# A change to a kernel

A Trainium2 kernel in raw Bass. Each change is traced through the code before it is run; then its result is given, and at the end why.

## The inputs

From the reference program:

~~~python
D_MODEL = 1024
BATCH = 1
SEQ = 512
DEPTH = 2
GRID_W = 64
CTX_LEN = 256
HEAD_DIM = 64
N_Q_HEADS = 8
N_KV_HEADS = 2
GQA_GROUP = N_Q_HEADS // N_KV_HEADS
ROPE_THETA = 10000.0
Q_BLOCK = 128
DN_HEADS = 4
DN_HEAD_DIM = 64
CONV_K = 5
HG_HEADS = 4
HG_HEAD_DIM = 64
CHUNK = 64
N_EXPERTS = 16
D_EXPERT = 1408
CAPACITY_FACTOR = 2
MOD_INIT = 0.5
ATTN_Q_W = N_Q_HEADS * HEAD_DIM
ATTN_KV_W = N_KV_HEADS * HEAD_DIM
DN_W = DN_HEADS * DN_HEAD_DIM
HG_W = HG_HEADS * HG_HEAD_DIM
IN_COLS = ATTN_Q_W + 2 * ATTN_KV_W + 4 * DN_W + 4 * DN_HEADS + 5 * HG_W
kernel_name = 'hybrid_prefix_dit_trunk'
_drawn_inputs = setup_inputs
def setup_inputs(seed: int = 0) -> dict:
    key = jax.random.key(seed)
    ks = jax.random.split(key, 20)
    f32 = jnp.float32
    def nrm(k, shape, scale):
        return jax.random.normal(k, shape, f32) * scale
    dt = jnp.exp(jax.random.uniform(ks[12], (DEPTH, 2, DN_HEADS), f32, math.log(1e-3), math.log(1e-1)))
    return {
        'x': nrm(ks[0], (BATCH, SEQ, D_MODEL), 1.0),
        'c': nrm(ks[1], (BATCH, D_MODEL), 1.0),
        'ctx': nrm(ks[2], (BATCH, CTX_LEN, D_MODEL), 1.0),
        'c_ctx': nrm(ks[3], (D_MODEL,), 1.0),
        'w_mod': nrm(ks[4], (DEPTH, D_MODEL, 6 * D_MODEL), MOD_INIT * D_MODEL ** -0.5),
        'b_mod': nrm(ks[5], (DEPTH, 6 * D_MODEL), 0.01),
        'w_in': nrm(ks[6], (DEPTH, D_MODEL, IN_COLS), D_MODEL ** -0.5),
        'w_out': nrm(ks[7], (DEPTH, D_MODEL, D_MODEL), D_MODEL ** -0.5),
        'attn_q_norm': 1.0 + nrm(ks[8], (DEPTH, HEAD_DIM), 0.1),
        'attn_k_norm': 1.0 + nrm(ks[9], (DEPTH, HEAD_DIM), 0.1),
        'dn_conv': nrm(ks[10], (DEPTH, CONV_K, 3 * DN_W), CONV_K ** -0.5),
        'dn_a_log': jnp.log(jax.random.uniform(ks[11], (DEPTH, 2, DN_HEADS), f32, 1.0, 16.0)),
        'dn_dt_bias': dt + jnp.log(-jnp.expm1(-dt)),
        'dn_norm': 1.0 + nrm(ks[13], (DEPTH, DN_HEAD_DIM), 0.1),
        'hg_lower_bounds': nrm(ks[14], (DEPTH, 2, HG_W), 0.1),
        'hg_norm': 1.0 + nrm(ks[15], (DEPTH, HG_HEAD_DIM), 0.1),
        'moe_router': nrm(ks[16], (DEPTH, D_MODEL, N_EXPERTS), D_MODEL ** -0.5),
        'moe_w_gate': nrm(ks[17], (DEPTH, N_EXPERTS, D_MODEL, D_EXPERT), D_MODEL ** -0.5),
        'moe_w_up': nrm(ks[18], (DEPTH, N_EXPERTS, D_MODEL, D_EXPERT), D_MODEL ** -0.5),
        'moe_w_down': nrm(ks[19], (DEPTH, N_EXPERTS, D_EXPERT, D_MODEL), D_EXPERT ** -0.5),
    }
def setup_inputs(seed=0):
    import zlib
    import numpy as np
    out = dict(_drawn_inputs(seed))
    spreads = {}
    factors = {'ctx': 2.798,
     'b_mod': 4.637,
     'attn_q_norm': 8.0,
     'attn_k_norm': 8.0,
     'dn_norm': 3.743,
     'hg_lower_bounds': 8.0,
     'hg_norm': 3.715}
    for name, (base, spread) in spreads.items():
        noise = np.random.default_rng([zlib.crc32(name.encode()), seed]).standard_normal(out[name].shape)
        drawn = base * np.exp(spread * noise) if base else spread * noise
        out[name] = jnp.asarray(drawn.astype(out[name].dtype))
    for name, factor in factors.items():
        out[name] = (out[name] * factor).astype(out[name].dtype)
    return out
~~~

## The kernel

This version passes the check below. Parts that the changes do not touch are left out, as marked.

~~~python
from contextlib import ExitStack
import concourse.bass as bass
from concourse import mybir
import numpy as np
F32 = mybir.dt.float32
F32R = mybir.dt.float32r
I32 = mybir.dt.int32
U32 = mybir.dt.uint32
ACT = mybir.ActivationFunctionType
ALU = mybir.AluOpType
AX = mybir.AxisListType.X
P = 128
DEPTH, D = 2, 1024
CTX, LAT = 256, 512
TOK = CTX + LAT
NT, NT_CTX, NT_LAT = TOK // P, CTX // P, LAT // P
KT = D // P
# ... lines 18 to 26 left out
NE, FF = 16, 1408
# ... lines 28 to 33 left out
GROUPS = [(0, 512, "T"), (512, 256, "T"), (768, 384, "C"), (1152, 384, "C"),
          (1536, 272, "T"), (1808, 512, "C"), (2320, 256, "C"), (2576, 512, "T")]
N_MOD = 6 * D // 512
N_IN = 7 + 7 * DEPTH
N_FIRST = 5
# ... lines 39 to 44 stand in the diff
PAIRS = 8
LEAD = 2
DOWN_GROUPS = [(0, 2), (2, 4), (4, 6), (6, 7), (7, 8), (8, 9), (9, 10), (10, 11)]
def out_tiles(layer):
    return range(NT_CTX if layer == DEPTH - 1 else 0, NT)
def out_from(layer):
    return out_tiles(layer)[0]
CONST = {}
def _layout():
    at = 0
    for name, n in (("ident", 128), ("lvl0", 7 * 64), ("lvl1", 7 * 64), ("strict0", 128), ("strict1", 128),
                    ("incl0", 128), ("incl1", 128), ("chunkind", 256), ("causal0", 64), ("causal1", 64),
                    ("ident64", 64), ("cc", 256), ("ss", 256)):
        CONST[name] = (at, n)
        at += n
    return at
N_CONST = _layout()
def constants():
# ... lines 63 to 68 left out
    def put(name, a):
        at, n = CONST[name]
# ... lines 71 to 104 left out
        self.sem, self.per_layer = sem, per_layer
    def n(self, layer, count):
        return layer * self.per_layer + count
def trunk_program(nc, t):
    ctx = ExitStack()
    with ctx:
        def sb(name, shape, dt=F32):
            return ctx.enter_context(nc.sbuf_tensor(name, shape, dt))
        def sem(name, per_layer=0):
            return Signal(ctx.enter_context(nc.semaphore(name)), per_layer)
        const = sb("const", [P, N_CONST])
        rowsT = sb("rowsT", [P, 84])
        condT = sb("condT", [P, 2 * KT])
        small = sb("small", [P, DEPTH, 4 * HD + 16])
        modC = sb("modC", [P, 4, KT, 2])
        gates = sb("gates", [2, 2, D])
# ... lines 121 to 129 left out
        rsum = sb("rsum", [P, 48])
# ... lines 131 to 156 left out
        ps = ctx.enter_context(nc.psum_tensor("ps", [P, 8, 512], F32))
        def view(at, *dims):
            n = int(np.prod(dims))
            assert at + n <= ARENA
            v = arena[:, at:at + n]
            if len(dims) == 1:
                return v
            names = "abcde"[:len(dims)]
            return v.rearrange(f"p ({' '.join(names)}) -> p {' '.join(names)}", **dict(zip(names, dims)))
        def cst(name):
            at, n = CONST[name]
            return const[:, at:at + n]
        rows = view(42000, P)[0:84, :]
        ident = cst("ident")
        lvl = [cst(f"lvl{d}").rearrange("p (l t) -> p l t", l=7) for d in range(2)]
        lvl_i = [cst(f"lvl{d}").bitcast(I32).rearrange("p (l t) -> p l t", l=7) for d in range(2)]
        hT = view(0, KT, TOK)
        wst = [view(6144 + 4096 * i, KT, 512) for i in range(WRING)]
# ... lines 175 to 179 left out
        hgt = view(29840, NT, 512)
        ycat = view(32912, NT, D)
        modrow = view(18944, 6144)
# ... lines 183 to 188 stand in the diff
        qkT = view(18944, 5, TOK)
        prob = [view(3840 + TOK * i, TOK) for i in range(2)]
        probT = [view(5376 + TOK * i, TOK) for i in range(2)]
# ... lines 192 to 229 left out
        down_lo = share("down_lo", 11264, FT, D)
        hi = [share(f"hi{i}", at, 2 * FF) for i, at in enumerate((31616, 34432, X_AT, X_AT + 2 * FF))]
        hT2 = view(11264, KT, TOK)
        xn2 = view(22528, NT, D)
# ... lines 234 to 239 left out
        xtok = view(22528, D)
        sg = view(24576, FF)
        xe = view(30208, KT, CAP)
        ye = view(39360, D)
        gateM = view(42592, D)
        xsplit3 = [share(f"xsplit3_{i}", at, KT, 2, CAP) for i, at in enumerate((28672, 25984))]
        hTm = share("hTm", 37248, FT, CAP)
        hTm_lo = share("hTm_lo", 38304, FT, CAP)
        xsplit2 = [share(f"xsplit2_{i}", at, KT, 2, CAP_L) for i, at in enumerate((28672, 23552))]
        hsplit = share("hsplit", 37248, FT, 2, CAP_L)
        up_c = sg
        gate_c = view(25984, FF)
        y_low = view(25984, D)
# ... lines 253 to 258 stand in the diff
        s_rowsT = sem("s_rowsT")
        s_cond = sem("s_cond")
        s_setup = sem("s_setup")
        wload = [sem(f"wload{i}") for i in range(WRING)]
        wfree = sem("wfree", LOADS)
        bmod = sem("bmod", 32)
        mload = [sem(f"mload{i}", 16 * N_MOD // MRING) for i in range(MRING)]
# ... lines 266 to 271 stand in the diff
        act_rs = sem("act_rs", 2)
        normed = sem("normed", 12)
        normT = sem("normT", 16)
        hT_a = sem("hT_a", 8)
# ... lines 276 to 319 left out
        step = sem("step", 22)
# ... lines 321 to 324 left out
        outv = sem("outv", 12)
# ... lines 326 to 369 left out
        scat = sem("scat", 16 * NE)
# ... lines 371 to 406 left out
        def link(ins):
            counts["dve"] += 1
            ins.then_inc(dve_step.sem, 1)
            nc.vector.wait_ge(dve_step.sem, counts["dve"])
# ... lines 411 to 416 left out
        def staged(eng, layer, g):
            n = layer * LOADS + g
            eng.wait_ge(wload[n % WRING].sem, 16 * (n // WRING + 1))
            return wst[n % WRING]
        def proj_units(layer):
            for g, (c0, n, kind) in enumerate(GROUPS):
                if kind == "T":
                    for i in range(NT):
                        cols = (0, n)
                        if i < out_from(layer):
                            if g == 0:
                                continue
                            cols = {4: (256, 272), 7: (0, 256)}.get(g, cols)
                        yield g, kind, i, 0, cols
                else:
                    for c in range(n // P):
                        for seg in range(2):
                            if seg == 0 and out_from(layer) and g in (2, 5) and c < 2:
                                continue
                            yield g, kind, c, seg, (0, (CTX, LAT)[seg])
        def unit_at(layer, g):
            return sum(u[0] < g for u in proj_units(layer))
        def sync_program(sp):
# ... lines 440 to 446 stand in the diff
                        for r in range(2):
                            sp.dma_start(modrow[r:r + 1, :], t["b_mod"][layer:layer + 1, :]).then_inc(bmod.sem, 16)
                    sp.dma_start(mst[g % MRING], t["w_mod"][layer][:, g * 512:(g + 1) * 512]
# ... lines 450 to 459 stand in the diff
                        .then_inc(wload[k % WRING].sem, 16)
                sp_experts(sp, layer)
            sp.wait_ge(x_out.sem, x_out.n(DEPTH - 1, 16))
            sp.wait_ge(scat.sem, scat.n(DEPTH - 1, 16 * NE))
        def scalar_program(act):
# ... lines 465 to 472 left out
            for layer in range(DEPTH):
                for j, name in enumerate(("attn_q_norm", "attn_k_norm", "dn_norm", "hg_norm")):
                    ins.append((small[:, layer, j * HD:(j + 1) * HD], t[name][layer].partition_broadcast(P)))
                for j, name in enumerate(("dn_a_log", "dn_dt_bias")):
# ... lines 477 to 483 left out
            nc.scalar.activation(condT[:, :], ps[:, 7, 68:84], ACT.Silu).then_inc(s_cond.sem, 1)
            nc.scalar.activation(rowsT[:, :], ps[:, 7, 0:84], ACT.Copy).then_inc(s_cond.sem, 1)
# ... lines 486 to 498 left out
        def act_norm(act, layer, which):
            act.wait_ge(s_in.sem, 16 * (N_IN - N_FIRST))
            if which == 0 and layer:
                act.wait_ge(scat.sem, scat.n(layer - 1, 16 * NE))
# ... lines 503 to 522 left out
            for f in range(0, KT, 2):
                act.wait_ge(normT.sem, normT.n(layer, 8 * which + f + 1))
                if f == 0:
                    act.wait_ge(modcol.sem, modcol.n(layer, 1))
                b = 2 * (f % 3)
                for v, (bank, c0, n) in enumerate(((b + 1, CTX, LAT), (b, 0, CTX))):
                    ins = nc.scalar.activation((hT if which == 0 else hT2)[:, f, c0:c0 + n], ps[:, bank, 0:n], ACT.Identity,
                                               scale=modC[:, 2 * which + 1, f, v:v + 1],
                                               bias=modC[:, 2 * which, f, v:v + 1])
# ... lines 532 to 534 left out
        def act_proj(act, layer):
            turn_at = unit_at(layer, 7)
            for u, (g, kind, a, seg, (n0, n)) in enumerate(proj_units(layer)):
# ... lines 538 to 568 left out
                if u >= turn_at and u < turn_at + 5:
# ... lines 570 to 572 left out
                    nc.scalar.activation(qkT[:, p, c1:512], ps[:, 6, c1:512], ACT.Copy)
                    nc.scalar.activation(qkT[:, p, 512:768], ps[:, 7, 0:256], ACT.Copy).then_inc(qktev.sem, 1)
        def tensor_program(pe):
            pe.wait_ge(s_first.sem, 16 * N_FIRST)
            nc.tensor.transpose(ps[:, 7, 0:84], rows[:, :], ident[0:84, 0:84]).then_inc(s_rowsT.sem, 1)
            pe.wait_ge(s_cond.sem, 1)
            for layer in range(DEPTH):
# ... lines 580 to 582 left out
                pe_attention(pe, layer)
                pe_deltanet(pe, layer)
                pe_hgrn(pe, layer)
                pe_out(pe, layer)
# ... lines 587 to 592 stand in the diff
                w = mst[g % MRING]
                if g >= 2:
                    pe.wait_ge(modadd.sem, modadd.n(layer, g - 1))
                for f in range(KT):
                    ins = nc.tensor.matmul(ps[0:2, g % 2, :], lhsT=cT[:, f, :], rhs=w[:, f, :],
                                           start=(f == 0), stop=(f == KT - 1))
                ins.then_inc(modmm.sem, 1)
            pe.wait_ge(modadd.sem, modadd.n(layer, N_MOD))
            for m, part in enumerate((0, 1, 3, 4)):
                for f in range(KT):
                    c0 = part * D + f * P
                    at = 2 * (m * KT + f)
                    ins = nc.tensor.transpose(ps[:, 6, at:at + 2], modrow[0:2, c0:c0 + P], ident[0:2, 0:2])
            ins.then_inc(modT.sem, 1)
        def pe_norm(pe, layer, which):
            for f in range(KT):
# ... lines 609 to 614 left out
                for i in range(NT):
                    bank, c0 = (b, i * P) if i < NT_CTX else (b + 1, (i - NT_CTX) * P)
# ... lines 617 to 655 left out
        def vector_program(dve):
# ... lines 657 to 660 left out
            nc.vector.tensor_copy(selM[:, CAP_L:CAP], ident[0:2, 1:2].broadcast_to([2, CAP_C]))
# ... lines 662 to 667 left out
            link(nc.vector.tensor_tensor(lbw[:, 3, :], lbw[:, 1, :], lbw[:, 2, :], ALU.add))
# ... lines 669 to 671 left out
            link(nc.vector.tensor_tensor(lbw[:, 5, :], lbw[:, 4, :], lbw[:, 5, :], ALU.add))
            nc.vector.tensor_tensor(lbT[:, 0, :], lbw[:, 4, :], lbw[:, 4, :], ALU.subtract)
            link(nc.vector.tensor_tensor(lbT[:, 1, :], lbw[:, 5, :], lbw[:, 4, :], ALU.subtract))
            nc.vector.tensor_scalar(omlT[:, :, :], lbT[:, :, :], -1.0, 1.0, ALU.mult, ALU.add)
            for layer in range(DEPTH):
# ... lines 677 to 679 left out
                dve_deltanet(dve, layer)
                dve_hgrn(dve, layer)
                dve_out(dve, layer)
# ... lines 683 to 688 stand in the diff
                row = modrow[0:2, g * 512:(g + 1) * 512]
                part = g // 2
                if part in (2, 5):
                    dst = gates[:, part // 3, (g % 2) * 512:(g % 2) * 512 + 512]
                else:
                    dst = row
                nc.vector.tensor_tensor(dst, ps[0:2, g % 2, :], row, ALU.add).then_inc(modadd.sem, 1)
            dve.wait_ge(modT.sem, modT.n(layer, 1))
            for m in range(4):
                src = ps[:, 6, 16 * m:16 * m + 16].rearrange("p (f v) -> p f v", v=2)
                ins = nc.vector.tensor_scalar(modC[:, m, :, :], src, float(m % 2), None, ALU.add)
            ins.then_inc(modcol.sem, 1)
        def dve_norm(dve, layer, which):
            dve.wait_ge(sumsq.sem, sumsq.n(layer, 6 * which + 6))
            nc.vector.tensor_scalar(ss2[:, 0:NT], ss[:, 0:NT], 1.0 / D, EPS, ALU.mult, ALU.add) \
# ... lines 704 to 708 left out
            dve.wait_ge(modcol.sem, modcol.n(layer, 1))
            for f in range(1, KT, 2):
                dve.wait_ge(normT.sem, normT.n(layer, 8 * which + f + 1))
                b = 2 * (f % 3)
                for v, (bank, c0, n) in enumerate(((b + 1, CTX, LAT), (b, 0, CTX))):
                    ins = nc.vector.tensor_scalar((hT if which == 0 else hT2)[:, f, c0:c0 + n], ps[:, bank, 0:n],
                                                  modC[:, 2 * which + 1, f, v:v + 1],
                                                  modC[:, 2 * which, f, v:v + 1], ALU.mult, ALU.add)
                ins.then_inc(hT_v.sem, 1)
        def attn_units(layer):
            return NQ * len(out_tiles(layer))
        def attn_pairs(layer):
            return attn_units(layer) // 2
        def attn_pair(layer, n):
            qt, j = divmod(n, 4)
            qt = (qt + NT_CTX) % NT
            return qt, j, (NT_CTX if qt < NT_CTX else NT)
# ... lines 726 to 731 stand in the diff
            sqh = sq.rearrange("p (i h d) -> p i h d", h=10, d=HD)
            qh = qk.rearrange("p i (h d) -> p i h d", d=HD)
            ssh, ss2h, rsh = (v[:, 0:60].rearrange("p (i h) -> p i h", h=10) for v in (ss, ss2, rs))
# ... lines 735 to 737 left out
            for a, b, h0 in parts:
                link(nc.vector.tensor_tensor(sqh[:, a:b, h0:], qh[:, a:b, h0:], qh[:, a:b, h0:], ALU.mult))
                link(nc.vector.tensor_reduce(ssh[:, a:b, h0:], sqh[:, a:b, h0:], AX, ALU.add))
            nc.vector.tensor_scalar(ss2[:, 0:60], ss[:, 0:60], 1.0 / HD, EPS, ALU.mult, ALU.add) \
# ... lines 742 to 744 left out
            for a, b, h0 in parts:
                link(nc.vector.tensor_tensor(qh[:, a:b, h0:], qh[:, a:b, h0:],
                                             rsh[:, a:b, h0:].unsqueeze(3).broadcast_to([P, b - a, 10 - h0, HD]),
                                             ALU.mult))
            for i in range(NT):
                if i >= i0:
                    src = qk[:, i, 0:512].rearrange("p (k j d) -> p k j d", k=2, d=HD)
                    dst = qn[:, i, 0:512].rearrange("p (j k d) -> p k j d", k=2, d=HD)
                    w = small[:, layer, 0:HD].unsqueeze(1).unsqueeze(1).broadcast_to([P, 2, 4, HD])
# ... lines 754 to 827 left out
        def act_attention(act, layer):
            def exps(n):
                nk = attn_pair(layer, n)[2]
                for kv in range(2):
# ... lines 832 to 835 left out
                    nc.scalar.activation(prob[kv][:, 0:nk * P],
                                         ps[:, b:b + 2, :].rearrange("p b n -> p (b n)")[:, 0:nk * P], ACT.Exp,
                                         bias=nmax[:, u:u + 1], accum_out=rsum[:, u:u + 1]).then_inc(expd.sem, 1)
# ... lines 839 to 850 left out
        def pe_attention(pe, layer):
# ... lines 852 to 854 left out
            def scores(n):
# ... lines 856 to 858 left out
                for n0 in range(0, nk * P, 512):
                    w = min(512, nk * P - n0)
                    for kv in range(2):
                        part = slice(kv * HD, (kv + 1) * HD)
# ... lines 863 to 901 left out
        def dve_deltanet(dve, layer):
# ... lines 903 to 924 left out
            nc.vector.tensor_scalar(ss2[:, 0:48], ss[:, 0:48], EPS, None, ALU.add).then_inc(dn_ss.sem, 1)
# ... lines 926 to 934 left out
            for d in range(2):
                base = 6 * d
# ... lines 937 to 948 left out
                for i in range(NT):
                    link(nc.vector.tensor_tensor(Dm[:, i], Dm[:, i], mask_bc(causal), ALU.mult))
                    dve.wait_ge(gram.sem, gram.n(layer, base + i + 1))
                    for hb in range(2):
                        bank = 2 * (i % 3) + hb
# ... lines 954 to 963 left out
                for level in range(LEVELS):
                    m = mask_bc(lvl[d][:, level, :])
                    first = 36 * d + 6 * level
                    for i in range(NT):
                        if level == 0:
                            dve.wait_ge(pairs.sem, pairs.n(layer, base + i + 1))
# ... lines 970 to 994 left out
                for i in range(NT):
                    dve.wait_ge(gmm.sem, gmm.n(layer, base + i + 1))
# ... lines 997 to 1009 left out
                dve.wait_ge(gev_a.sem, gev_a.n(layer, base + 6))
                for n in range(NCH - 1):
                    dve.wait_ge(step.sem, step.n(layer, 11 * d + n + 1))
                    nc.vector.tensor_tensor(S[:, seq[n + 1], :, :],
                                            ps[:, 4 + n % 2, 0:128].rearrange("p (b v) -> p b v", b=2),
                                            Uc[:, seq[n], :, :], ALU.add).then_inc(stepv.sem, 1)
                outs = list(out_tiles(layer))
                base_o = len(outs) * d
                def fresh_values(i):
                    dve.wait_ge(zmm.sem, zmm.n(layer, base_o + outs.index(i) + 1))
                    for hb in range(2):
                        bank = 2 * (i % 2) + hb
# ... lines 1022 to 1032 left out
                def outputs(i):
# ... lines 1034 to 1037 left out
                    if d == 0:
                        nc.vector.tensor_tensor(yd, ot, src, ALU.add).then_inc(outv.sem, 1)
                    else:
                        link(nc.vector.tensor_tensor(ot, ot, src, ALU.add))
                        nc.vector.tensor_tensor(yd, yd, ot, ALU.add).then_inc(outv.sem, 1)
# ... lines 1043 to 1047 left out
                dve.wait_ge(outv.sem, outv.n(layer, base_o + len(outs)))
# ... lines 1049 to 1072 left out
        def act_deltanet(act, layer):
# ... lines 1074 to 1079 left out
            nc.scalar.activation(gb[:, :, :], gb[:, :, :], ACT.Ln, bias=1.0).then_inc(gate_a.sem, 1)
            for i in range(NT):
# ... lines 1082 to 1085 left out
                nc.scalar.activation(dt[:, i, 512:768], ps[:, b + 1, 0:256], ACT.Copy).then_inc(dtev.sem, 1)
# ... lines 1087 to 1097 left out
            for d in range(2):
                base = 6 * d
                if d == 1:
                    act.wait_ge(outv.sem, outv.n(layer, len(out_tiles(layer))))
                for i in range(NT):
                    act.wait_ge(decay.sem, decay.n(layer, base + i + 1))
# ... lines 1104 to 1106 left out
                nc.scalar.activation(vke[:, :, :, 0:HD], dt[:, :, 512:768].rearrange("p i (h d) -> p i h d", d=HD),
                                     ACT.Copy).then_inc(vke_v.sem, 1)
                for level in range(1, LEVELS):
                    for i in range(NT):
                        act.wait_ge(umm.sem, umm.n(layer, 36 * d + 6 * level + i + 1))
                        if level == 1:
                            act.wait_ge(pairs.sem, pairs.n(layer, base + 6))
                        if level > 1:
                            act.wait_ge(trm.sem, trm.n(layer, 30 * d + 6 * (level - 2) + i + 1))
                        nc.scalar.activation(Um[:, i], ps[:, 6 + i % 2, 0:256].rearrange("p (h t) -> p h t", h=4),
                                             ACT.Copy).then_inc(uev.sem, 1)
                for i in range(NT):
                    act.wait_ge(ymm.sem, ymm.n(layer, base + i + 1))
                    nc.scalar.activation(ysol[:, i].rearrange("p h t -> p (h t)"), ps[:, i, :], ACT.Copy) \
                        .then_inc(yev.sem, 1)
                for i in range(NT):
                    act.wait_ge(gmm.sem, gmm.n(layer, base + i + 1))
                    act.wait_ge(gev_v.sem, gev_v.n(layer, base + i + 1))
                    for par in range(2):
                        bank = 2 * (i % 2) + par
# ... lines 1127 to 1131 left out
        def pe_deltanet(pe, layer):
# ... lines 1133 to 1152 left out
            for d in range(2):
                base = 6 * d
                if d == 1:
                    pe.wait_ge(outv.sem, outv.n(layer, len(out_tiles(layer))))
                strict, incl = cst(f"strict{d}"), cst(f"incl{d}")
                ind = cst("chunkind").rearrange("p (c m) -> p c m", c=2)
                for i in range(NT):
                    pe.wait_ge(gbr.sem, gbr.n(layer, base + i + 1))
# ... lines 1161 to 1168 left out
                for i in range(NT):
                    if i >= 3:
                        pe.wait_ge(pairs.sem, pairs.n(layer, base + i - 2))
# ... lines 1172 to 1187 left out
                for level in range(LEVELS):
# ... lines 1189 to 1195 left out
                    for i in range(NT):
                        pe.wait_ge(nl.sem, nl.n(layer, first + i + 1))
                        if level == 0:
                            if i == 0:
                                pe.wait_ge(pairs.sem, pairs.n(layer, base + 6))
# ... lines 1201 to 1221 left out
                pe.wait_ge(yev.sem, yev.n(layer, base + 6))
                for i in range(NT):
                    if i >= 2:
                        pe.wait_ge(gev_a.sem, gev_a.n(layer, base + i - 1))
# ... lines 1226 to 1242 left out
                pe.wait_ge(gev_a.sem, gev_a.n(layer, base + 6))
                seq = order(d)
                for n in range(NCH - 1):
# ... lines 1246 to 1251 left out
                    ins.then_inc(step.sem, 1)
# ... lines 1253 to 1255 left out
                def apply_values(i):
                    n = outs.index(i)
                    pe.wait_ge(vnw.sem, vnw.n(layer, base_o + n + 1))
                    if n >= 2:
                        pe.wait_ge(outv.sem, outv.n(layer, base_o + n - 1))
# ... lines 1261 to 1279 left out
        def dve_hgrn(dve, layer):
            i0, c0 = out_from(layer), 2 * out_from(layer)
            for d in range(2):
# ... lines 1283 to 1361 left out
                for n in range(NCH - 1):
                    for pair in range(2):
                        ins = nc.vector.scalar_tensor_tensor(Sh[:, seq[n + 1], pair, :], Sh[:, seq[n], pair, :],
                                                             ec[:, pair, seq[n]:seq[n] + 1], Uh[:, seq[n], pair, :],
                                                             ALU.mult, ALU.add)
# ... lines 1367 to 1369 left out
                outs = list(out_tiles(layer))
                for n, i in enumerate(outs):
                    dve.wait_ge(hout.sem, hout.n(layer, len(outs) * d + n + 1))
                    y = ycat[:, i, 768:1024]
                    for hb in range(2):
# ... lines 1375 to 1378 left out
                        else:
                            ins = nc.vector.tensor_tensor(dst, dst, src, ALU.add)
                    link(ins)
                    nc.vector.tensor_tensor(y, y, ps[:, 4 + i % 2, 0:256], ALU.add).then_inc(houtv.sem, 1)
                dve.wait_ge(houtv.sem, houtv.n(layer, len(outs) * (d + 1)))
            dve_squares(dve, layer, 1, 768)
            dve_gated(dve, layer, 1, 768, hgt[:, :, 256:512])
            nc.vector.memset(ss[:, 60:61], 0.0).then_inc(mixed.sem, 1)
        def act_hgrn(act, layer):
            for d in range(2):
                f = hgc[:, 2 + 2 * d:4 + 2 * d, :]
                if d == 1:
                    act.wait_ge(houtv.sem, houtv.n(layer, len(out_tiles(layer))))
                else:
                    act.wait_ge(outv.sem, outv.n(layer, 2 * len(out_tiles(layer))))
                act.wait_ge(f_v.sem, f_v.n(layer, 4))
                for j in range(2):
                    ins = nc.scalar.activation(gpad[:, j, :, 1:CHUNK + 1],
# ... lines 1397 to 1402 stand in the diff
                    nc.scalar.activation(z, z, ACT.Exp).then_inc(zexp.sem, 1)
                act.wait_ge(er_v.sem, er_v.n(layer, d + 1))
                exps(0)
                for j in range(2):
                    nc.scalar.activation(ED[:, j].rearrange("p (c t) -> p c t", c=NCH), Cc[:, j, :, off:off + CHUNK],
                                         ACT.Exp)
                nc.scalar.activation(ec[:, :, :], Cc[:, :, :, CHUNK:CHUNK + 1].rearrange("p j c o -> p j (c o)"), ACT.Exp)
# ... lines 1410 to 1415 stand in the diff
                for i in range(NT):
                    act.wait_ge(umh.sem, umh.n(layer, 6 * d + i + 1))
                    for par in range(2):
                        ins = nc.scalar.activation(Uh[:, 2 * i + par, :, :],
                                                   ps[:, 2 * (i % 2) + par, 0:128].rearrange("p (b t) -> p b t", b=2),
# ... lines 1421 to 1426 stand in the diff
                for n in range(14):
                    level, j = divmod(n, 2)
                    if n < 12:
                        pe.wait_ge(zmul.sem, zmul.n(layer, 12 * d + n + 1))
                    if n >= 3:
                        pe.wait_ge(hpred.sem, hpred.n(layer, 14 * d + n - 2))
                    for hb in range(2):
                        for c in range(2 * out_from(layer), NCH):
                            sl = slice(c * CHUNK, (c + 1) * CHUNK)
                            if n < 12:
                                a = b = Z[n % 4][HB[hb], sl]
                            else:
                                a, b = kk[HB[hb], j, sl], hgc[HB[hb], j, sl]
# ... lines 1440 to 1445 stand in the diff
                for i in range(NT):
                    if i >= 2:
                        pe.wait_ge(ketev.sem, ketev.n(layer, 6 * d + i - 1))
                    for j in range(2):
                        ins = nc.tensor.transpose(ps[:, 6 + i % 2, j * P:(j + 1) * P], kd[:, j, i * P:(i + 1) * P], ident)
# ... lines 1451 to 1464 left out
                outs = list(out_tiles(layer))
                for n, i in enumerate(outs):
# ... lines 1467 to 1511 left out
        def act_out(act, layer):
            for f in range(6):
# ... lines 1514 to 1517 left out
                nc.scalar.activation(yT[:, f, 512:768], ps[:, b + 1, 0:256], ACT.Copy).then_inc(yt_a.sem, 1)
# ... lines 1519 to 1523 left out
        def dve_out(dve, layer):
# ... lines 1525 to 1532 left out
            for u in range(2 * len(outs)):
# ... lines 1534 to 1540 left out
                nc.vector.tensor_tensor(xs, xs, otmp2[u % 2], ALU.add).then_inc(wov.sem, 1)
        def sp_experts(sp, layer):
            wg, wu, wd = t["moe_w_gate"], t["moe_w_up"], t["moe_w_down"]
            def gate_up(e, k):
                if not isinstance(e, int) or e > 0:
                    sp.wait_ge(used.sem, e * USES + used.n(layer, k - 3 if k >= 6 else k - 11))
                    sp.sem_inc(gu_free.sem, 1)
                elif k >= 4:
                    sp.wait_ge(used.sem, used.n(layer, k - 3))
                for part in range(2):
                    m, row = divmod(2 * k + part, KT)
                    src = (wg, wu)[m][layer, bass.ds(e, 1), row * P:(row + 1) * P, :].rearrange("e p n -> p (e n)")
                    sp.dma_start(gu[k % 4][:, part * FF:(part + 1) * FF], src).then_inc(guld[k % 4].sem, 16)
            def downs(e, n):
                r0, r1 = 4 * n, min(4 * n + 4, FT)
                if not isinstance(e, int) or e > 0:
                    last = max(d for d, (a, _) in enumerate(DOWN_GROUPS) if a < r1)
                    sp.wait_ge(used.sem, e * USES + used.n(layer, LEAD + PAIRS + last + 1 - USES))
                    sp.sem_inc(down_free.sem, 1)
                src = wd[layer, bass.ds(e, 1), r0 * P:r1 * P, :].rearrange("e (r p) n -> p (e r) n", p=P)
                sp.dma_start(down[:, r0:r1, :], src).then_inc(dld[n].sem, 16)
            sp.wait_ge(wov.sem, wov.n(layer, 2 * len(out_tiles(layer))))
            for k in range(4):
                gate_up(0, k)
            sp.wait_ge(logit.sem, logit.n(layer, 1))
# ... lines 1566 to 1611 left out
        def pe_experts(pe, layer):
# ... lines 1613 to 1639 left out
            def turn_x(e):
                pe.wait_ge(gath.sem, e * 16 + gath.n(layer, 16))
                pe.sem_inc(landed.sem, 1)
                for f in range(KT):
                    bank, c0 = (7, f * rows_e) if folded(layer) else (6 + f // 4, (f % 4) * P)
# ... lines 1645 to 1760 left out
        def act_experts(act, layer):
            tiles, seqs, rows_e = expert_shape(layer)
            xsplit = xsplit2 if folded(layer) else xsplit3
            def high(e, p, is_last=False):
# ... lines 1765 to 1774 left out
                nc.scalar.activation(hi_part(p, is_last), whole(p), ACT.Copy).then_inc(hi_a.sem, 1)
            def gathered(e, par):
                for half in range(2):
                    act.wait_ge(xtm.sem, e * 2 + xtm.n(layer, 2 if folded(layer) else half + 1))
                    for f in range(4 * half, 4 * half + 4):
                        for v, (n, c0) in enumerate(seqs):
                            bank, at = (7, f * rows_e) if folded(layer) else (6 + half, (f % 4) * P + c0)
                            ins = nc.scalar.activation(xe[:, f, c0:c0 + n], ps[:, bank, at:at + n],
                                                       ACT.Identity, scale=modC[:, 3, f, v:v + 1],
                                                       bias=modC[:, 2, f, v:v + 1])
                    ins.then_inc(xe_w.sem, 1)
                act.wait_ge(xe_w.sem, e * 2 + xe_w.n(layer, 2))
                nc.scalar.activation(xsplit[par][:, :, 0, :], xe[:, :, 0:rows_e], ACT.Copy).then_inc(xe_a.sem, 1)
            def expert(e, par, is_last):
                cols = [slice(512 * b, min(512 * b + 512, FF)) for b in range(3)]
                for p in range(2, 5):
                    high(e, p, is_last)
                if folded(layer):
# ... lines 1793 to 1797 left out
                    for b in range(3):
                        n = cols[b].stop - cols[b].start
                        nc.scalar.activation(gate_c[:, cols[b]], ps[:, b, 0:n], ACT.Copy).then_inc(gate_cp.sem, 1)
# ... lines 1801 to 1807 left out
                    for b in (0, 2):
                        n = cols[b].stop - cols[b].start
                        nc.scalar.activation(up_c[:, cols[b]], ps[:, 3 + b, 0:n], ACT.Copy).then_inc(up_a.sem, 1)
                    for p in steps(7, 10, is_last):
                        high(e, p, is_last)
                    for half, (f0, f1) in enumerate(((0, 8), (8, FT))):
                        act.wait_ge(h2_v.sem, e * 2 + h2_v.n(layer, half + 1))
                        nc.scalar.activation(hsplit[:, f0:f1, 0, :], h2[:, f0:f1, :], ACT.Copy).then_inc(hs_a.sem, 1)
# ... lines 1816 to 1821 left out
                    for half in range(2):
                        nc.scalar.activation(y_low[0:CAP_L, half * 512:half * 512 + 512], ps[CAP_L:2 * CAP_L, 3 + half, :],
                                             ACT.Copy).then_inc(ylow_a.sem, 1)
                else:
# ... lines 1826 to 1829 left out
                    for b in range(3):
                        n = cols[b].stop - cols[b].start
                        nc.scalar.activation(sg[0:rows_e, cols[b]], ps[0:rows_e, b, 0:n], ACT.Silu).then_inc(h_a.sem, 1)
                    for p in steps(6, 9, is_last):
                        high(e, p, is_last)
                    for b in range(3):
                        act.wait_ge(htm.sem, e * 3 + htm.n(layer, b + 1))
                        nt = min(4, FT - 4 * b)
                        nc.scalar.activation(hTm[:, 4 * b:4 * b + nt, :],
                                             ps[:, 3 + b, 0:nt * CAP].rearrange("p (f c) -> p f c", c=CAP),
                                             ACT.Copy).then_inc(hta.sem, 1)
# ... lines 1841 to 1861 left out
        def dve_choose(dve, layer):
# ... lines 1863 to 1893 left out
            for r in range(CAP_L // 8):
                now, then = affA[r % 2][0:wide, :], affA[(r + 1) % 2][0:wide, :]
                top, at = best[0:wide, 8 * r:8 * r + 8], found[0:wide, 8 * r:8 * r + 8]
# ... lines 1897 to 1910 left out
        def dve_experts(dve, layer):
# ... lines 1912 to 1917 left out
            def outputs(e, is_last):
# ... lines 1919 to 1921 left out
                if folded(layer):
                    for half in range(2):
                        cols = slice(512 * half, 512 * half + 512)
# ... lines 1925 to 1927 left out
                        nc.vector.scalar_tensor_tensor(ye[0:rows_e, cols], y_low[0:rows_e, cols], w,
                                                       gateM[0:rows_e, cols], ALU.mult, ALU.mult).then_inc(ye_v.sem, 1)
                else:
                    dve.wait_ge(used.sem, e * USES + used.n(layer, use(USES - 1, is_last) + 1))
                    for half in range(2):
                        cols = slice(512 * half, 512 * half + 512)
                        nc.vector.scalar_tensor_tensor(ye[0:rows_e, cols], ps[0:rows_e, 6 + half, :], w,
                                                       gateM[0:rows_e, cols], ALU.mult, ALU.mult).then_inc(ye_v.sem, 1)
# ... lines 1936 to 1938 left out
            def expert(e, is_last):
                cols = [slice(512 * b, min(512 * b + 512, FF)) for b in range(3)]
# ... lines 1941 to 1943 left out
                if folded(layer):
                    nc.vector.tensor_copy(up_c[:, cols[1]], ps[:, 4, :]).then_inc(up_v.sem, 1)
# ... lines 1946 to 1982 left out
        def pool_program(pool):
            for layer in range(DEPTH):
# ... lines 1985 to 2006 left out
                for e in range(NE):
                    pool.wait_ge(ye_v.sem, ye_v.n(layer, 2 * e + 3))
                    nc.gpsimd.indirect_dma_start(
                        out=table, out_offset=bass.IndirectOffsetOnAxis(ap=row_of[0:rows_e, e:e + 1].bitcast(U32), axis=0),
                        in_=ye[0:rows_e, :], in_offset=None, compute_op=ALU.add).then_inc(scat.sem, 16)
# ... lines 2012 to 2016 left out
                    pool.wait_ge(scat.sem, scat.n(layer, 16 * e + 16))
# ... lines 2018 to 2040 left out
~~~

## The check

Each version is built for the chip and then run in the instruction-level simulator with its race detector on. The run must end, and the outputs must be finite and agree with the reference within bounds. A version can fail by a data race, a semaphore race, a deadlock, NaN or inf, wrong values, a read of memory that it has not written, or a refusal by the build. The simulator fills memory that was never written with NaN and refuses most reads of bytes that still belong to an earlier tile.

## Change 1, to the kernel above

~~~diff
--- before.py
+++ after.py
@@ -39,6 +39,9 @@
 LOADS = len(GROUPS) + 2
 WRING = 2
 MRING = 4
+HID = 2 * N_MOD
+HID_STORES = HID // 3
+AHEAD = [(KT * HID // 2) * s // 14 for s in range(15)]
 X_AT = 43616
 ARENA = X_AT + NT * D
 USES = 16
@@ -183,6 +186,11 @@
         mst = [view(at, KT, 512) for at in (6144, 10240, 14336, 25088)]
         xn = ycat
         extra = 39056
+        hid_w = [view(at, KT, 256) for at in (18944, 20992, 40592)]
+        hid_row = [view(at, 768) for at in (17728, 42640)]
+        mod_rows = view(42000, P)[0:96, :]
+        bias_rows = view(42128, P)[0:48, :]
+        gate_bias = view(18944, 2, D)[0:2]
         sq = view(32912, 3840)
         qn = view(32912, NT, 640)
         rope2 = view(36752, 640)
@@ -253,6 +261,7 @@
         s_gate = view(27392, FT, CAP_L)
         h2 = view(40384, FT, CAP_L)
         xn_rows = nc.dram_tensor("xn_rows", (TOK, D), F32, kind="Internal").ap()
+        mod_dram = nc.dram_tensor("mod_dram", (2, 6 * D), F32, kind="Internal").ap()
         x_rows = nc.dram_tensor("x_rows", (TOK, D), F32, kind="Internal").ap()
         s_first = sem("s_first")
         s_in = sem("s_in")
@@ -266,6 +275,8 @@
         modmm = sem("modmm", N_MOD)
         modadd = sem("modadd", N_MOD)
         modT = sem("modT", 1)
+        modout = sem("modout")
+        gate_in = sem("gate_in")
         modcol = sem("modcol", 1)
         sumsq = sem("sumsq", 12)
         rstd = sem("rstd", 2)
@@ -440,7 +451,10 @@
             for layer in range(DEPTH):
                 if layer:
                     sp.wait_ge(used.sem, used.n(layer - 1, USES * NE))
-                for g in range(N_MOD):
+                    sp.wait_ge(modout.sem, 16 * HID_STORES)
+                    sp.dma_start(mod_rows, mod_dram.rearrange("v (j p) -> (v j) p", p=P)).then_inc(bmod.sem, 16)
+                    sp.dma_start(bias_rows, t["b_mod"][layer].rearrange("(j p) -> j p", p=P)).then_inc(bmod.sem, 16)
+                for g in range(0 if layer else N_MOD):
                     if g >= MRING:
                         sp.wait_ge(modmm.sem, modmm.n(layer, g - MRING + 1))
                     if g == 2:
@@ -450,10 +464,24 @@
                                  .rearrange("(f p) n -> p f n", p=P)).then_inc(mload[g % MRING].sem, 16)
                 for g, (src, n) in enumerate(loads(layer)):
                     k = layer * LOADS + g
-                    if g < WRING:
+                    if g < WRING and layer == 0:
                         sp.wait_ge(modmm.sem, modmm.n(layer, N_MOD - MRING + g + 1))
                     if k >= WRING:
                         sp.wait_ge(wfree.sem, k - WRING + 1)
+                    if layer and g == WRING:
+                        for m, part in enumerate((2, 5)):
+                            cols = slice(part * D, (part + 1) * D)
+                            sp.dma_start(gates[:, m, :], mod_dram[:, cols]).then_inc(gate_in.sem, 16)
+                            for r in range(2):
+                                sp.dma_start(gate_bias[r:r + 1, m, :], t["b_mod"][layer:layer + 1, cols]) \
+                                    .then_inc(gate_in.sem, 16)
+                    if g == len(GROUPS) and layer < DEPTH - 1:
+                        sp.wait_ge(outv.sem, outv.n(layer, 2 * len(out_tiles(layer))))
+                        for c in range(HID):
+                            if c >= 3:
+                                sp.wait_ge(modmm.sem, modmm.n(1, c - 2))
+                            sp.dma_start(hid_w[c % 3], t["w_mod"][layer + 1][:, c * 256:(c + 1) * 256]
+                                         .rearrange("(f p) n -> p f n", p=P)).then_inc(mload[c % 3].sem, 16)
                     if g == len(GROUPS):
                         sp.wait_ge(houtv.sem, houtv.n(layer, 2 * len(out_tiles(layer))))
                     sp.dma_start(wst[k % WRING][:, :, 0:n], src.rearrange("(f p) n -> p f n", p=P)) \
@@ -587,6 +615,12 @@
                 pe_norm(pe, layer, 1)
                 pe_experts(pe, layer)
         def pe_mod(pe, layer):
+            if layer:
+                pe.wait_ge(bmod.sem, bmod.n(layer, 32))
+                nc.tensor.transpose(ps[:, 2, 0:96], mod_rows, ident[0:96, 0:96])
+                nc.tensor.transpose(ps[:, 2, 96:144], bias_rows, ident[0:48, 0:48]).then_inc(modT.sem, 1)
+                pe.wait_ge(modcol.sem, modcol.n(layer, 1))
+                return
             cT = condT[:, :].rearrange("p (v f) -> p f v", v=2)
             for g in range(N_MOD):
                 pe.wait_ge(mload[g % MRING].sem, mload[g % MRING].n(layer, 16 * (g // MRING + 1)))
@@ -683,6 +717,15 @@
                 dve_norm(dve, layer, 1)
                 dve_experts(dve, layer)
         def dve_mod(dve, layer):
+            if layer:
+                dve.wait_ge(modT.sem, modT.n(layer, 1))
+                link(nc.vector.tensor_copy(rsum[:, :], ps[:, 2, 96:144]))
+                for m, part in enumerate((0, 1, 3, 4)):
+                    src = ps[:, 2, 0:96].rearrange("p (v j) -> p j v", v=2)[:, KT * part:KT * part + KT, :]
+                    bias = rsum[:, KT * part:KT * part + KT].unsqueeze(2).broadcast_to([P, KT, 2])
+                    ins = nc.vector.scalar_tensor_tensor(modC[:, m, :, :], src, float(m % 2), bias, ALU.add, ALU.add)
+                ins.then_inc(modcol.sem, 1)
+                return
             dve.wait_ge(bmod.sem, bmod.n(layer, 32))
             for g in range(N_MOD):
                 dve.wait_ge(modmm.sem, modmm.n(layer, g + 1))
@@ -726,6 +769,9 @@
         def unit_bank(n, kv):
             return 4 * (n % 2) + 2 * kv
         def dve_attention(dve, layer):
+            if layer:
+                dve.wait_ge(gate_in.sem, 16 * 6)
+                nc.vector.tensor_tensor(gates[:, :, :], gates[:, :, :], gate_bias, ALU.add)
             dve.wait_ge(projev.sem, projev.n(layer, unit_at(layer, 2)))
             i0 = out_from(layer)
             parts = [(i0, NT, 0)] + [(0, i0, NQ)] * (i0 > 0)
@@ -1397,6 +1443,23 @@
                                                f[:, j, :].rearrange("p (c t) -> p c t", c=NCH), ACT.Ln)
                 ins.then_inc(g_a.sem, 1)
                 off = 1 - d
+                def mod_rows_out(step):
+                    if layer == DEPTH - 1:
+                        return
+                    for c in range(HID // 2 * d, HID // 2 * (d + 1)):
+                        if not (step >= 0 and AHEAD[step] < KT * (c - HID // 2 * d + 1) <= AHEAD[step + 1]):
+                            continue
+                        bank, c0 = hid_at(c)
+                        k, third = divmod(c, 3)
+                        if third == 0 and k >= 2:
+                            act.wait_ge(modout.sem, 16 * (k - 1))
+                        act.wait_ge(modmm.sem, modmm.n(1, c + 1))
+                        nc.scalar.activation(hid_row[k % 2][0:2, 256 * third:256 * third + 256], ps[0:2, bank, c0:c0 + 256],
+                                             ACT.Copy).then_inc(modadd.sem, 1)
+                        if third == 2:
+                            act.wait_ge(modadd.sem, modadd.n(1, c + 1))
+                            act.dma_start(mod_dram[:, 768 * k:768 * k + 768], hid_row[k % 2][0:2, :]) \
+                                .then_inc(modout.sem, 16)
                 def exps(n):
                     act.wait_ge(zsub.sem, zsub.n(layer, 12 * d + n + 1))
                     z = Z[n % 4][:, 2 * out_from(layer) * CHUNK:]
@@ -1410,6 +1473,9 @@
                 nc.scalar.activation(ER, ER, ACT.Exp).then_inc(er_a.sem, 1)
                 for n in range(1, 12):
                     exps(n)
+                    mod_rows_out(n - 1)
+                for step in range(11, 14):
+                    mod_rows_out(step)
                 for i in range(NT):
                     act.wait_ge(kett.sem, kett.n(layer, 6 * d + i + 1))
                     nc.scalar.activation(ket[:, i, :], ps[:, 6 + i % 2, 0:256], ACT.Copy).then_inc(ketev.sem, 1)
@@ -1421,6 +1487,22 @@
                                                    ACT.Copy)
                     ins.then_inc(uhev.sem, 1)
                 act_gated(act, layer, d)
+        def hid_at(c):
+            return 6 + c % 2, 256
+        def pe_next_mod(pe, d, step):
+            cT = condT[:, :].rearrange("p (v f) -> p f v", v=2)
+            base = KT * HID // 2 * d
+            for u in range(base + AHEAD[step], base + AHEAD[step + 1]):
+                c, f = divmod(u, KT)
+                bank, c0 = hid_at(c)
+                if f == 0:
+                    pe.wait_ge(mload[c % 3].sem, mload[c % 3].n(1, 16 * (c // 3 + 1)))
+                    if c >= 2:
+                        pe.wait_ge(modadd.sem, modadd.n(1, c - 1))
+                ins = nc.tensor.matmul(ps[0:2, bank, c0:c0 + 256], lhsT=cT[:, f, :], rhs=hid_w[c % 3][:, f, :],
+                                       start=(f == 0), stop=(f == KT - 1))
+                if f == KT - 1:
+                    ins.then_inc(modmm.sem, 1)
         def pe_hgrn(pe, layer):
             pe.wait_ge(outv.sem, outv.n(layer, 2 * len(out_tiles(layer))))
             for d in range(2):
@@ -1440,6 +1522,10 @@
                             ins = nc.tensor.matmul(ps[HB[c % 2], 2 * (n % 3) + hb, c // 2 * HD:c // 2 * HD + HD],
                                                    lhsT=a, rhs=b, start=True, stop=True)
                     ins.then_inc(hgram.sem, 1)
+                    if layer < DEPTH - 1:
+                        pe_next_mod(pe, d, n)
+                if layer < DEPTH - 1:
+                    pe.wait_ge(modadd.sem, modadd.n(1, HID // 2 * (d + 1)))
                 pe.wait_ge(qe_v.sem, qe_v.n(layer, d + 1))
                 kd = ER if d == 0 else ED
                 qd = ED if d == 0 else ER
~~~

### Trace

1. The diff in order.
 - Constants: `HID = 24`, `HID_STORES = 8`, `AHEAD = 96*s//14` = 0, 6, 13, 20, 27, 34, 41, 48, 54, 61, 68, 75, 82, 89, 96.
 - Views: `hid_w` at 18944, 20992 and 40592 (2048 words each), `hid_row` at 17728 and 42640, `mod_rows`, `bias_rows`, `gate_bias`; DRAM `mod_dram`; semaphores `modout`, `gate_in`.
 - SP: layer 1 drops its 12 modulation loads and reads `mod_dram` back; layer 0 streams 24 pieces of `w_mod[1]` before the `w_out` load.
 - PE and DVE `*_mod`: the layer 1 path becomes two transposes into bank 2 and an add into `modC`.
 - DVE attention: adds the gate bias.
 - ACT hgrn: `mod_rows_out` copies PSUM to `hid_row` and stores it.
 - PE hgrn: `pe_next_mod` multiplies into banks 6 and 7, columns 256:512.

2. Do the reused counters still agree? `bmod` has 32 per layer: layer 0 issues two DMAs, layer 1 two more, so `bmod.n(1,32)` = 64. `mload` has 48 per layer: layer 0 gives three loads per slot, and piece c of layer 1 waits for 48+16*(c//3+1). `modmm` starts at 12 and rises 24; `modadd` likewise. `modT` and `modcol` rise once per layer. `gate_in` gets 2*(1+2) = 6 DMAs, and 96 is waited for. All counts agree.

3. Does the piece schedule match between PE and ACT? Local piece c ends at unit 8(c+1). Ends 8, 16, 24, 32, 40, 48 fall in steps 1 to 6; 56, 64, 72 in steps 8, 9, 10; 80, 88, 96 in steps 11, 12, 13. ACT calls steps 0 to 10 after `exps(1)` to `exps(11)`, then 11 to 13. Each piece is met exactly once per d.

4. Can ACT and PE wait on each other? At `mod_rows_out(n - 1)` ACT needs PE's step n-1, which follows gram n-1, which needs `zmul` n and so `zexp` of exps(n-1), already issued. PE's `modadd.n(1, c - 1)` needs ACT's copy of piece c-2, earlier in ACT's order. SP's load c needs `modmm` of piece c-3. No cycle shows in the printed lines; DVE's inner order in hgrn is left out.

5. PSUM: gram writes use `2 * (n % 3) + hb`, banks 0 to 5. Piece c uses bank 6 + c%2, and a piece reuses a bank only after ACT's copy of c-2. One group is open at a time per bank, so the `start` of one cannot clear another's bits. Ket transposes use banks 6 and 7 only after `modadd.n(1, HID // 2 * (d + 1))`. For d = 1, the first piece comes after gram 0, which needs a `zexp` that ACT issues after its ket copies for d = 0. Closed by that chain.

6. Layer 1 `pe_mod`: `mod_rows` is [96,128] from `(v j) p` with j = 48, and `bias_rows` is [48,128]; outputs fill columns 0:96 and 96:144 of bank 2. DVE copies the bias to `rsum` (48 columns, exactly its width) and adds with a single PSUM tensor input, as the Trainium skill's page on PSUM asks for VectorE. `link` orders the `rsum` read. PE waits for `modcol` before reusing banks. Legal and ordered.

7. Gates: `gate_bias` takes 18944..20992, loaded at g = 2 of layer 1, after `used` reached all of layer 0's experts. DVE waits for 96 before the add. `qkT` at the same place is written only after DVE's later normalisation. Closed in the printed lines.

8. DRAM: `mod_dram` is written by eight stores of 768 columns, 8*768 = 6144, all columns. SP waits for `16 * HID_STORES` = 128, the total of every store, before reading. That wait can only be met by all eight.

9. Arena overlap: `hid_w` loads start after both directions of `outv`. The deltanet and hgrn views are in lines left out, so only the printed ones can be compared: `hgt` 29840..32912, `ycat` 32912..39056 and `wst` 6144..14336 do not meet 17728..18496, 18944..23040 or 40592..43408. The end, 43408, is below `X_AT` 43616.

10. Reuse of `hid_row`: two slots, one semaphore. The lines are `if third == 0 and k >= 2: act.wait_ge(modout.sem, 16 * (k - 1))` and `.then_inc(modout.sem, 16)`. Trip by trip: store 0 (slot 0) goes out after piece 2; store 1 (slot 1) after piece 5, with no wait on store 0. At piece 6, k = 2, ACT waits for 16 and then overwrites slot 0. At that point stores 0 and 1 may both be in flight.

11. Can the value 16 come from something other than store 0? Both stores increment `modout`. ACT's wait for `modadd` before store 1 concerns the copies only. The Trainium skill's DMA page says completion is not FIFO per issuing engine, that each engine's share posts its own +1, and that two DMAs in flight on one semaphore can pass a wait before the older has landed. A two-row store has k at most 2, so HWDGE posts at least 14 at once; two stores give 28 with no data landed. The wait for 16 is therefore met by either store's increments.

12. Does anything else order store 0 before store 1 or before the overwrite? SP reads `modout` only in layer 1. PE and DVE never wait on it. For k = 3 the wait is 32 with stores 0, 1, 2 issued and store 2 possibly open; for k = 7 it is 96 with seven issued. The same ambiguity recurs for every k from 2 to 7. By contrast `wload`, `mload`, `guld` and `dld` each give a slot its own semaphore.

13. Weighing: counts, banks, schedule and shapes close. The one open place is `modout`: an intermediate threshold with two stores outstanding, first reached at piece 6 of layer 0, d = 0. Its data side is a possible overwrite of `hid_row[0]` under a live read, but the wait itself is ambiguous on every schedule where store 0 is not known complete. The remaining doubt is whether the detector takes stores of one queue as completing in order. The forecast is a semaphore race.

Verdict before the run: it fails with a semaphore race (chance of passing: 30 in 100).

### Result

The version failed with a semaphore race.

~~~text
SemaphoreRace: Activation (I-1482) waits for semaphore $116 modout >= 16, which can be met by Activation (I-1462) (incremented it to 16) and also by Activation (I-1476) (incremented it to 32): on hardware the wait may pass after either.
~~~

## Trying a fix

Steps 10 to 12 found it: the wait of `modout` for 16 at k = 2 admits increments of I-1462 (store 0) and I-1476 (store 1). Each store must wait for all earlier ones. Additionally, nothing printed holds later `hid_row` overwrites, such as `gateM` at 42592, behind the last stores.

~~~diff
--- before.py
+++ after.py
@@ -1452,6 +1452,4 @@
                         bank, c0 = hid_at(c)
                         k, third = divmod(c, 3)
-                        if third == 0 and k >= 2:
-                            act.wait_ge(modout.sem, 16 * (k - 1))
                         act.wait_ge(modmm.sem, modmm.n(1, c + 1))
                         nc.scalar.activation(hid_row[k % 2][0:2, 256 * third:256 * third + 256], ps[0:2, bank, c0:c0 + 256],
@@ -1459,4 +1457,6 @@
                         if third == 2:
                             act.wait_ge(modadd.sem, modadd.n(1, c + 1))
+                            if k:
+                                act.wait_ge(modout.sem, 16 * k)
                             act.dma_start(mod_dram[:, 768 * k:768 * k + 768], hid_row[k % 2][0:2, :]) \
                                 .then_inc(modout.sem, 16)
@@ -1477,4 +1477,6 @@
                 for step in range(11, 14):
                     mod_rows_out(step)
+                if layer < DEPTH - 1 and d == 1:
+                    act.wait_ge(modout.sem, 16 * HID_STORES)
                 for i in range(NT):
                     act.wait_ge(kett.sem, kett.n(layer, 6 * d + i + 1))
~~~

Before store k exactly k stores are issued and 16*k is their full total, so no wait is ambiguous. Store k - 2 has landed before its slot is overwritten, since store k - 1 waited for it, and the copies still overlap one store. The last wait precedes `ketev`, so later users of the slots follow it. No semaphore is added and stores need no other engine, so no deadlock arises. Arena overlaps in left-out lines remain the main risk. Chance of passing: 73 in 100.

The patched version failed with a data race.

~~~text
RaceCondition: Single-core race (core 0)
WRITE(arena_49) without proper synchronization with prior op READ(arena_49) which is DVE instruction #1554, but this WRITE is only synchronized with DVE instructions through #1553.
Prior Instruction I-18234 : DVE TensorTensor wait:S[gate_in]>=96 out=[dt.float32@gates_set:[[2048, 2], [1, 2048]]] in=[dt.float32@gates_set:[[2048, 2], [1, 2048]], dt.float32@arena_49_set+18944:[[49760, 2], [1, 2048]]] op=AluOpType.add 
Current Instruction I-2176 : ACT Activation wait:S[proj]>=59 out=[dt.float32@arena_49_set+19206:[[49760, 128], [1, 512]]] in=[dt.float32@ps_set+2048:[[4096, 128], [1, 512]], 0, 1, 0] func=ActivationFunctionType.Copy  update:S[projev]++1
~~~

### A second try, on top of the first

The first fault is gone; the run now reaches layer 1, and a fault it hid shows. ACT I-2176 writes 512 words at arena 19206 after `proj` 59. DVE I-18234 (DVE #1554) reads `gate_bias`, 18944 to 20992, and ACT is ordered only behind #1553. Layer 0 has 48 projection units and layer 1 has 10 before g = 2, so 59 is likely the first unit of g = 2. Step 7 compared only `qkT`. The `gate_bias` view and its load at g = `WRING` set this off; nothing puts that unit behind the add. A wait alone would leave the bias over projection space whose other writers are unprinted. The third `hid_w` slot, 40592, already served in layer 0 behind both directions of `outv`, so load there and add at the start of `dve_hgrn`.

~~~diff
--- before.py
+++ after.py
@@ -191,5 +191,5 @@
         mod_rows = view(42000, P)[0:96, :]
         bias_rows = view(42128, P)[0:48, :]
-        gate_bias = view(18944, 2, D)[0:2]
+        gate_bias = view(40592, 2, D)[0:2]
         sq = view(32912, 3840)
         qn = view(32912, NT, 640)
@@ -469,5 +469,6 @@
                     if k >= WRING:
                         sp.wait_ge(wfree.sem, k - WRING + 1)
-                    if layer and g == WRING:
+                    if layer and g == len(GROUPS):
+                        sp.wait_ge(outv.sem, outv.n(layer, 2 * len(out_tiles(layer))))
                         for m, part in enumerate((2, 5)):
                             cols = slice(part * D, (part + 1) * D)
@@ -770,7 +771,4 @@
             return 4 * (n % 2) + 2 * kv
         def dve_attention(dve, layer):
-            if layer:
-                dve.wait_ge(gate_in.sem, 16 * 6)
-                nc.vector.tensor_tensor(gates[:, :, :], gates[:, :, :], gate_bias, ALU.add)
             dve.wait_ge(projev.sem, projev.n(layer, unit_at(layer, 2)))
             i0 = out_from(layer)
@@ -1325,4 +1323,7 @@
                 apply_values(NT - 1)
         def dve_hgrn(dve, layer):
+            if layer:
+                dve.wait_ge(gate_in.sem, 16 * 6)
+                link(nc.vector.tensor_tensor(gates[:, :, :], gates[:, :, :], gate_bias, ALU.add))
             i0, c0 = out_from(layer), 2 * out_from(layer)
             for d in range(2):
~~~

The projection no longer meets the bias. The new place holds 2048 words, exactly one `hid_w` slot, and its load follows the same `outv` wait as in layer 0. SP needs only earlier projection and deltanet work, so DVE's wait for 96 closes no cycle. The add precedes every DVE signal of hgrn. The risks are a left-out reader of `gates` before those signals and a further fault in the expert stage. Chance of passing: 77 in 100.

The patched version passed the check.

The run confirms both mends together, not each alone or on a chip. "Each store must wait for all earlier ones" is too strong: the reuse needs store k - 2 landed, through a full count or a semaphore per slot. As written, two stores no longer overlap. The second try also rests on left-out lines: which other code uses 40592 to 42640 in layer 1, and whether anything reads `gates` before the add, is not printed, and only the passing run speaks for them. The gate load moves behind layer 1's deltanet, giving up its early start. That projection space has other writers was a guess at left-out lines.

## Why change 1 failed

Two rules decide the runs. The first is in the message and in the Trainium skill's DMA page: completion is not FIFO per issuing engine, so two stores in flight on one semaphore can fill each other's count. Before the change there were no such stores.

The second: a buffer is free for its next writer only once that writer is ordered behind its last reader; views at the same arena offset share the bytes. Before the change layer 1 added the gate bias in `dve_mod`, out of `modrow`. PE waited for every `modadd` before the transposes whose result feeds `modC`, so the normalisation and the projection came after those reads. Moving the add to the head of `dve_attention` took it out of that chain.

A chip could be harmed by the first fault: HWDGE posts the increments of unused engines at once, so the wait may pass while store 0 still reads `hid_row[0]`, and the next copy would put wrong modulation values in `mod_dram`. Not run on a chip.

The trace in hindsight. The forecast was right, for the true cause. Steps 10 to 12 decided it, and their recount holds: stores follow pieces 2 and 5, `k` = 3 waits for 32, and `k` = 7 for 96 with seven issued.

Step 7 is false in "Closed in the printed lines": it looked at `qkT` and missed the projection's own writes over `gate_bias`, which the first try's run reported as a data race. So step 13 is false in "The one open place is `modout`". Step 9 also passed over a printed view: `gateM` (42592..43616) covers `hid_row[1]` (42640..43408), and in the failing version no printed wait in layer 0 covers the last stores' reads. The patched version waits for all eight stores before `ketev` of d = 1; no run shows whether the check would have refused the code without that wait.

The first result settles the doubt for this wait: the detector does not take the increments of these two stores on one queue as landing in order.

To carry over. When a change puts DMAs for several buffer slots on one semaphore, check at each wait whether a DMA that it does not count can already have been issued; if so, that DMA can meet the wait, unless it was issued only after the counted ones had landed. When a change moves a read of shared bytes later, list every writer of those bytes up to the new place.
